# A change to a kernel

A Trainium2 kernel in raw Bass. Each change is traced through the code before it is run; then its result is given, and at the end why.

## The inputs

From the reference program:

~~~python
D_MODEL = 1024
BATCH = 1
SEQ = 256
DEPTH = 2
N_HEADS = 8
N_KV_HEADS = 2
HEAD_DIM = 64
ATTN_WIDTH = N_HEADS * HEAD_DIM
KV_WIDTH = N_KV_HEADS * HEAD_DIM
WINDOW = 128
ROT_DIM = HEAD_DIM // 4
ROPE_THETA = 500000.0
HGRN_HEADS = 4
HGRN_HEAD_DIM = 128
HGRN_WIDTH = HGRN_HEADS * HGRN_HEAD_DIM
CHUNK = 64
NORM_EPS = 1e-6
MASK_VALUE = -1e30
SPLITS = (ATTN_WIDTH, KV_WIDTH, KV_WIDTH, ATTN_WIDTH,
          HGRN_WIDTH, HGRN_WIDTH, HGRN_WIDTH, HGRN_WIDTH,
          D_MODEL, D_MODEL)
IN_WIDTH = 2 * ATTN_WIDTH + 2 * KV_WIDTH + 4 * HGRN_WIDTH + 2 * D_MODEL
DEPTH_2 = 1
N_ATT_HEADS = 8
ATT_WIDTH = N_ATT_HEADS * HEAD_DIM
Q_BLOCK = 128
CONV_WIDTH = 512
CONV_K = 3
N_GROUPS = 4
EXPERTS_PER_GROUP = 4
N_EXPERTS = N_GROUPS * EXPERTS_PER_GROUP
TOP_K_IN_GROUP = 2
D_EXPERT = 256
PLE_DIM = 256
EPS = 1e-6
NEG_INF = -1e30
PROJ_SIZES = (ATT_WIDTH, ATT_WIDTH, ATT_WIDTH, N_ATT_HEADS,
              CONV_WIDTH, CONV_WIDTH, CONV_WIDTH, D_MODEL, D_MODEL)
def setup_inputs(seed=0):
    out = dict(first_inputs(seed))
    for name, value in second_inputs(seed + 1).items():
        if name != "x":
            out[name + "_2"] = value
    return out
def setup_inputs(seed=0):
    import zlib
    import numpy as np
    out = dict(_drawn_inputs(seed))
    spreads = {}
    factors = {'attn_sinks': 8.0,
     'lb_logits': 6.515,
     'q_norm_g_2': 3.968,
     'k_norm_g_2': 4.785,
     'b_rg_2': 3.176,
     'b_re_2': 21.435,
     'ple_norm_g_2': 6.364}
    for name, (base, spread) in spreads.items():
        noise = np.random.default_rng([zlib.crc32(name.encode()), seed]).standard_normal(out[name].shape)
        drawn = base * np.exp(spread * noise) if base else spread * noise
        out[name] = __import__('jax').numpy.asarray(drawn.astype(out[name].dtype))
    for name, factor in factors.items():
        out[name] = (out[name] * factor).astype(out[name].dtype)
    return out
~~~

## The kernel

This version passes the check below. Parts that the changes do not touch are left out, as marked.

~~~python
from contextlib import ExitStack
import numpy as np
import concourse.bass as bass
from concourse import mybir
F32 = mybir.dt.float32
F32R = mybir.dt.float32r
I32 = mybir.dt.int32
U8 = mybir.dt.uint8
U32 = mybir.dt.uint32
ALU = mybir.AluOpType
ACT = mybir.ActivationFunctionType
AX = mybir.AxisListType.X
P = 128
TT = 2
D = 1024
HEAD = 64
KT = D // P
W = 512
RING = 3
# ... lines 20 to 44 left out
TM = T2 + NT2
EXPERTS = 16
STEPS = 16
# ... lines 48 to 54 left out
EXPERT_TILES = step_tiles()
AT_TILE = {key: TM + 1 + i for i, key in enumerate(EXPERT_TILES)}
TG = TM + 1 + len(EXPERT_TILES)
# ... lines 58 to 63 left out
def half(s):
# ... lines 65 to 68 left out
assert all(len(windows(s)) == 2 or BANKS[s] not in (BANKS[s - 1], BANKS[s + 1] if s + 1 < STEPS else None)
# ... lines 70 to 77 stand in the diff
LAST_PIECES = [(0, 0, W), (1, 0, W // 2), (1, W // 2, W)]
# ... lines 79 to 85 left out
def raw_slot(t):
    return t % RING if t < TM + RING else t - TM if t < TM + RAWS else raw_slot(t - RAWS)
# ... lines 88 to 97 left out
def loads_of(t):
    return sum(raw_slot(u) == raw_slot(t) for u in range(t + 1))
# ... lines 100 to 109 left out
        self.base = base
        self.first = first
        n = len(names)
        self.per = [(n + (p == first)) // 2 for p in range(2)]
    def turn(self, name, layer=0):
        i = self.names.index(name)
        pair = (self.first + i) % 2
        return pair, layer * self.per[pair] + self.base[pair] + i // 2 + 1
# ... lines 118 to 120 left out
    at, out = first, {}
# ... lines 122 to 127 left out
AUX2 = Turns(JOBS2, [AUX1.base[p] + 2 * AUX1.per[p] for p in range(2)], 1)
# ... lines 129 to 141 left out
def build(nc, A, out):
    ctx = ExitStack()
    with ctx:
# ... lines 145 to 148 left out
        raw = sb("raw", [P, RING, 2048])
# ... lines 150 to 153 left out
        hT_hi = sb("hT_hi", [P, KT, TT * P], F32R)
# ... lines 155 to 160 stand in the diff
        ga = sb("ga", [P, KT, TT * P])
# ... lines 162 to 180 left out
        ident = sb("ident", [P, P])
# ... lines 182 to 193 left out
        ones = sb("ones", [P, P])
# ... lines 195 to 205 left out
        bias = sb("bias", [P, 28])
        lower, lower_next = (sb(n, [P, 4])[:, :] for n in ("lower", "lower_next"))
        cT = sb("cT", [P, 256])
        one = sb("one", [P, 4])
        place = [arena]
        def late(name, shape, dt=F32, at=None):
            size = 4
            for n in shape[1:]:
                size *= n
            where = place[0] if at is None else at
            if at is None:
                place[0] += size
                assert place[0] <= arena_end
            return nc.alloc_sbuf_tensor_at("sb_" + name, shape, dt, offset=where)
        wf_hi, wf_lo = (late(f"wf_{n}", [P, KT, P], F32R, at=s_ring_at + i * 4 * KT * P) for i, n in enumerate(("hi", "lo")))
# ... lines 221 to 226 stand in the diff
        sil = late("sil", [P, 2, 2, 256])
        hid = late("hid", [P, 2, 2, 256])
        y_hi = [None, late("y1_hi", [P, D], F32R, at=pair_at)]
        y_lo = [None, late("y1_lo", [P, D], F32R, at=pair_at + 4 * D)]
        pick = late("pick", [P, TT, 256], F32R)
        pick_T = late("pick_T", [P, 2, 256], F32R)
        iota1 = late("iota1", [P, 256])
# ... lines 234 to 261 left out
        tri = sc128[:, 0:256]
# ... lines 263 to 268 left out
        wf_twice = wf[:, :, :].unsqueeze(2).broadcast_to([P, KT, 2, 8])
# ... lines 270 to 276 stand in the diff
        x_hi, x_lo = (t[:, :].rearrange("p (t k q) -> p t k q", t=TT, k=KT) for t in (w_hi3, w_lo3))
        def quarter(t, k):
            return t.rearrange("p (m k n) -> p k m n", m=2, k=4)[:, k]
        def part(first, *shape):
            n = 1
            for m in shape:
                n *= m
            out = small[:, first:first + n]
            if len(shape) == 2:
                return out.rearrange("p (a b) -> p a b", a=shape[0])
# ... lines 287 to 306 stand in the diff
        hid_half = [xm[:, 256 * i:256 * (i + 1)] for i in range(2)]
        low_factors = late("low_factors", [P, 24])[:, 0:17]
        all_ids = late("all_ids", [P, 256]).rearrange("p (j k n) -> p j k n", j=4, k=4)
        slot_id, group_id = part(764, 2), part(766, 4)
        not_below = part(774, 4, 4)
        def shifts_of(t):
            base = t[:, 0, 1:2]
            return bass.AP(tensor=base.tensor, offset=base.offset, ap=[list(base.ap[0]), [8, TT], [1, 4], [1, 4]])
        mm = [ctx.enter_context(nc.psum_tensor(f"mm{i}", [P, 1024], F32)) for i in range(2)]
        aux = [ctx.enter_context(nc.psum_tensor(f"aux{i}", [P, 1024], F32)) for i in range(2)]
# ... lines 317 to 322 left out
        def other_rows(w):
            return own_rows(1 - w)
# ... lines 325 to 331 left out
        raw_loaded = [sem(f"raw_loaded{i}") for i in range(RAWS)]
# ... lines 333 to 341 left out
        names = ("ident_ready", "iota_ready", "amask_ready", "cols_ready", "setup_pe", "lb_in", "lb_exp",
# ... lines 343 to 350 left out
                 "pT_lo_ready", "x_part", "wr_ready", "logits_T_ready", "logits_ready", "xT_ready", "x_hi_ready", "x_lo_ready", "router_ready", "shift_ready", "exp_ready", "use_ready", "use_counted",
                 "ffn_gain_in", "iota_done", "consts_ready", "ghot_ready", "rank_ready", "total_ready", "order_ready", "pick_ready", "slot_diag_ready",
# ... lines 353 to 359 stand in the diff
        def tile_width(tile):
# ... lines 361 to 370 left out
        def load_rows(engine, some, loaded):
            for name, src in some:
                a = COL_AT[name]
                dst = colrows[a:a + COL_COUNT[name], :]
                if src.shape[1] < P:
                    dst = dst.rearrange("r (two c) -> r two c", two=2)
                    src = src.unsqueeze(1).broadcast_to([1, 2, HEAD])
# ... lines 378 to 384 left out
        def _(sp):
            def load(t, halves, sofar):
                sp.wait_ge(lo_split, sofar + 1)
                sp.sem_inc(S["load_begun"], 1)
# ... lines 389 to 440 left out
            src = A["w_ple_2"].rearrange("(k p) n -> p k n", p=P)
# ... lines 442 to 445 left out
            for key in EXPERT_TILES:
                kind, s = key
                t = AT_TILE[key]
                if kind == "up0":
                    if s == 1:
                        sp.wait_ge(S["order_ready"], 2)
                    expert.append(sp.value_load(order_i[0:1, column(s):column(s) + 1], min_val=0, max_val=EXPERTS - 1))
                part = {"up0": 0, "up1": 1, "down": "down"}[kind]
                pieces = expert_halves(t, expert[s], part)
                if t == TM + 1:
                    sp.wait_ge(lo_split, RING + raw_before(t) + 1)
# ... lines 457 to 464 stand in the diff
                load_late(TG + i, halves(TG + i, tile))
            for i, (tt, a, b) in enumerate(OUT_PIECES):
                sp.wait_ge(S["final_ready"], i + 1)
                sp.dma_start(out[tt * P:(tt + 1) * P, a:b], x[:, tt, a:b]).then_inc(S["out_done"], 16)
            sp.wait_ge(S["out_done"], 16 * len(OUT_PIECES))
        @block.gpsimd
        def _(pool):
            angle_count = [0]
            def step(ins):
                angle_count[0] += 1
                ins.then_inc(S["angle_chain"], 1)
                pool.wait_ge(S["angle_chain"], angle_count[0])
# ... lines 477 to 511 left out
            for b in (1, 3):
                i = pool.affine_select(out=amask[:, b, :], in_=amask[:, b, :], compare_op=ALU.is_ge, fill=MASKED,
                                       base=0, pattern=[[-1, P]], channel_multiplier=1)
# ... lines 515 to 525 left out
            pool.memset(selneg, 0.0).then_inc(S["pool_chain"], 1)
            pool.memset(tri, 1.0).then_inc(S["pool_chain"], 1)
            pool.wait_ge(S["pool_chain"], 4)
            sel3 = selneg.rearrange("h (g c) -> h g c", g=8)
            pool.affine_select(out=sel3, in_=sel3, compare_op=ALU.not_equal, fill=-1.0, base=0,
                               pattern=[[-1, 8], [0, P]], channel_multiplier=1).then_inc(S["pool_chain"], 1)
            pool.wait_ge(S["pool_chain"], 5)
            pool.affine_select(out=sel3, in_=sel3, compare_op=ALU.not_equal, fill=-1.0, base=-64,
                               pattern=[[-1, 8], [0, P]], channel_multiplier=1).then_inc(S["selneg_ready"], 1)
            pool.affine_select(out=tri[:, 0:P], in_=tri[:, 0:P], compare_op=ALU.is_ge, fill=0.0, base=0,
                               pattern=[[1, P]], channel_multiplier=-1)
            pool.wait_ge(S["aT_lo_ready"], 5)
            pool.iota(counted[:, 0:256], pattern=[[1, 256]], base=1, channel_multiplier=0).then_inc(S["iota_done"], 1)
            pool.iota(counted[:, 256:258], pattern=[[P, 2]], base=1, channel_multiplier=1).then_inc(S["iota_done"], 1)
            pool.iota(counted[:, 280:344], pattern=[[1, 4], [4, 4], [1, 4]], base=1, channel_multiplier=0).then_inc(S["pool_chain"], 1)
            pool.wait_ge(S["pool_chain"], 6)
            pool.tensor_copy(next_ids.rearrange("p k n -> p (k n)"), counted[:, 280:344]).then_inc(S["pool_chain"], 1)
            pool.wait_ge(S["pool_chain"], 7)
# ... lines 544 to 552 left out
            pool.wait_ge(S["x_hi_ready"], 2)
# ... lines 554 to 560 stand in the diff
                                   ).then_inc(S["quarter_ready"], 1)
        @block.tensor
        def _(pe):
            pe.sem_inc(tile_done, RING)
            for p in range(2):
                pe.sem_inc(mm_free[p], 1)
                pe.sem_inc(aux_free[p], 1)
# ... lines 568 to 704 left out
            def pv(turn, u, n, vpart, shared):
                pe.wait_ge(S["pT_ready"], n * 3 + (u + 1))
                ps = begin(turn)
# ... lines 708 to 718 left out
                else:
                    for c in range(2):
                        for kt in range(2):
                            for odd in range(2):
                                i = 2 * c + odd
                                last = pe.matmul(ps[64 * odd:64 * odd + 64, c * P:(c + 1) * P], vpart(unit_heads(u)[i], kt),
                                                 p_of[:, 2 * i + kt, :], start=kt == 0, stop=kt == 1, skip_group_check=True)
                end(turn, last)
            def keep_busy(times):
                for i in range(times):
                    pe.matmul(aux[0][:, W:W + P], ident[:], ident[:], start=True, stop=True)
            pe.wait_ge(S["ident_ready"], 1)
            keep_busy(4)
            pe.wait_ge(in_norm_w, 16)
            pe.transpose(mm[1][:, 0:2 * KT], colrows[0:2 * KT, :], ident[0:2 * KT, 0:2 * KT]).then_inc(S["setup_pe"], 1)
            keep_busy(2)
            pe.wait_ge(in_x[0], 16)
            begin((1, 1))
            for k in range(4):
                for tt in range(TT):
                    last = pe.transpose(aux[1][:, k * 256 + tt * P:k * 256 + (tt + 1) * P], x[:, tt, k * P:(k + 1) * P], ident[:])
                if k == 1:
                    last.then_inc(S["x_half_T"], 1)
            end((1, 1), last)
            keep_busy(2)
            for L in range(2):
                def job(name):
                    return AUX1.turn(name, L)
                def level(j):
                    name = f"L{j}"
                    pe.wait_ge(S["W_ready"], level_count(j, L))
                    ps = begin(job(name))
# ... lines 751 to 926 left out
            def late_transposes():
                ps = begin(job("R1"))
# ... lines 929 to 936 left out
            def ranks():
                pe.wait_ge(S["ghot_ready"], 1)
                ps = aux[1]
# ... lines 940 to 953 stand in the diff
                pe.wait_ge(S["use_ready"], 2)
                ps = aux[0]
                pe.matmul(ps[:, W:W + 8], tri[:, 0:P], used_hot.rearrange("p t g -> p (t g)"), start=True, stop=False,
                          skip_group_check=True)
# ... lines 958 to 966 left out
            pe.wait_ge(lo_split, TM + RING + 1)
# ... lines 968 to 976 left out
            uses()
# ... lines 978 to 983 stand in the diff
            pe.wait_ge(S["x_lo_ready"], 3)
# ... lines 985 to 1006 left out
            def up(s, part):
# ... lines 1008 to 1028 left out
                for k in range(4):
# ... lines 1030 to 1035 left out
                    for w in windows(s):
# ... lines 1037 to 1040 left out
                        last = pe.matmul(dst, a_lo, q[0][:, k], start=False, stop=part == 1 and k == 3,
                                         skip_group_check=True)
                last.then_inc(tile_done, 1)
            def hidden_T(s):
                pe.wait_ge(S["hid_ready"], s + 1)
                if s >= 1:
                    pe.wait_ge(S["eT_lo_ready"], s)
                for k in range(2):
                    for w in windows(s):
                        last = pe.transpose(aux[1][:, W + k * 256 + w * P:W + k * 256 + (w + 1) * P],
                                            hid_of(s, w)[:, k * P:(k + 1) * P], ident[:])
                last.then_inc(S["eT_ready"], 1)
            def down(s):
                t = AT_TILE["down", s]
                pe.wait_ge(lo_split, nth_split(t) + RING + 1)
                pe.wait_ge(S["eT_lo_ready"], s + 1)
# ... lines 1057 to 1063 stand in the diff
                            last = products(mm[w][:, c * W:(c + 1) * W], lhs, k, w,
                                            [q[:, k, c * W:(c + 1) * W] for q in parts],
                                            s == 0 and k == 0, s == LAST_STEP[w] and k == 1)
                        if s == STEPS - 1 and c == 0:
                            last.then_inc(S["y_half"], 1)
                last.then_inc(tile_done, 1)
            for s in range(STEPS):
# ... lines 1071 to 1079 stand in the diff
            down(STEPS - 2)
            down(STEPS - 1)
            def scatter(w, c):
                bank = aux[0] if c == 0 else mm[0]
                pe.wait_ge(S["y_lo_ready"], 2 if w == 0 else 3 + c)
                for tt in range(TT):
                    for i, y in enumerate((y_hi[w], y_lo[w])):
                        last = pe.matmul(bank[:, tt * W:(tt + 1) * W], pick_T[:, w, tt * P:(tt + 1) * P],
                                         y[:, c * W:(c + 1) * W], start=w == 0 and i == 0, stop=w == 1 and i == 1,
                                         skip_group_check=True)
# ... lines 1090 to 1129 left out
        def _(act):
# ... lines 1131 to 1135 left out
            def link(ins):
                chain[0] += 1
                ins.then_inc(S["act_chain"], 1)
                act.wait_ge(S["act_chain"], chain[0])
# ... lines 1140 to 1419 left out
            def hi_late(t):
                act.wait_ge(raw_loaded[raw_slot(t)], 32 * loads_of(t))
                if split_before(t) is not None:
                    act.wait_ge(tile_done, RING + split_before(t) + 1)
                else:
                    act.wait_ge(S["gather_ready"], 4)
                act.activation(his[split_slot(t)], raws[raw_slot(t)], ACT.Copy).then_inc(hi_split, 1)
# ... lines 1427 to 1465 left out
            def high_quarter(t, k):
                ins = act.activation(quarter(his[split_slot(t)], k), quarter(raws[raw_slot(t)], k), ACT.Copy)
                ins.then_inc(S["quarter_hi"] if k < 3 else hi_split, 1)
# ... lines 1469 to 1473 left out
            gathered_high(0)
# ... lines 1475 to 1485 stand in the diff
            gathered_high(3)
            act.wait_ge(raw_loaded[raw_slot(TM + 2)], 32 * loads_of(TM + 2))
            act.wait_ge(tile_done, RING + split_before(TM + 2) + 1)
# ... lines 1489 to 1491 left out
            def silu(s):
                act.wait_ge(tile_done, RING + AT_TILE["up1", s] + 1)
                if whole(s):
                    w = half(s)
                    act.activation(sil[own_rows(w), s % 2, w, :], bank_of(s, w)[other_rows(w), 0:256], ACT.Silu,
                                   scale=low_factors[other_rows(w), 16:17]).then_inc(S["sil_ready"], 1)
                    return
                for w in windows(s):
                    ins = act.activation(sil[:, s % 2, w, :], bank_of(s, w)[:, 0:256], ACT.Silu, scale=slots[:, w, 16:17])
# ... lines 1501 to 1512 stand in the diff
                if w == 0:
                    act.wait_ge(tile_done, RING + AT_TILE["down", LAST_STEP[0]] + 1)
                act.activation(y_hi[w][:, cs], mm[w][:, cs], ACT.Copy).then_inc(S["y_hi_ready"], 1)
            def hi_until(s, done):
# ... lines 1517 to 1519 left out
            done = hi_until(0, 2)
            act.wait_ge(S["slots_taken"], 1)
            silu(0)
            for s in range(1, STEPS):
# ... lines 1524 to 1539 stand in the diff
                    act.wait_ge(S["tail_T_ready"], kk // 2 + 1)
                act.activation(hT_hi[:, kk, :], tail_T(kk), ACT.Copy, scale=gains_of("ple_norm")[:, kk:kk + 1]
                               ).then_inc(hT_hi_ready, 1)
            hi_late(TG + 3)
# ... lines 1544 to 1547 left out
            act.wait_ge(tile_done, TG + (RING + 2))
            for tt in range(TT):
                act.activation(pg[:, tt, 0:W], aux[0][:, tt * W:(tt + 1) * W], ACT.Sigmoid, scale=r[:, tt:tt + 1]
                               ).then_inc(S["pg_ready"], 1)
# ... lines 1552 to 1559 left out
        def _(dve):
            chain = [0]
            def link(ins):
                chain[0] += 1
                ins.then_inc(S["dve_chain"], 1)
                dve.wait_ge(S["dve_chain"], chain[0])
# ... lines 1566 to 1570 left out
            def tt_(out_, a, b, op):
                return dve.tensor_tensor(out_, a, b, op)
            def ts_(out_, a, s1, op0, s2=None, op1=None):
                if op1 is None:
                    return dve.tensor_scalar(out_, a, s1, None, op0)
                return dve.tensor_scalar(out_, a, s1, s2, op0, op1)
# ... lines 1577 to 1865 left out
                    dve.sem_inc(S["level_seen"], 1)
# ... lines 1867 to 2113 left out
            def constants():
# ... lines 2115 to 2120 left out
                for i in range(1, 4):
                    ins = dve.memset(not_below[:, i, 0:i], -0.5)
                link(ins)
                link(dve.memset(four_long, 1.0))
# ... lines 2125 to 2130 stand in the diff
                    ins = tt_(fold, fold, ident[:, 32 * j:32 * j + 20], ALU.add)
# ... lines 2132 to 2140 left out
            def split_low(t):
                dve.wait_ge(hi_split, nth_split(t) + RING + 1)
                tt_(los[split_slot(t)], raws[raw_slot(t)], his[split_slot(t)].bitcast(F32), ALU.subtract).then_inc(lo_split, 1)
# ... lines 2144 to 2149 left out
            dve.sem_inc(mm_free[1], 1)
# ... lines 2151 to 2155 left out
            dve.wait_ge(S["router_ready"], 1)
# ... lines 2157 to 2248 stand in the diff
                link(tt_(full2, is_at.unsqueeze(1).broadcast_to([P, TT, 4, 4]), ghot.unsqueeze(2).broadcast_to([P, TT, 4, 4]), ALU.mult))
                link(dve.tensor_reduce(at_hot, full2, AX, ALU.add))
                tt_(weights[:, :, 0:16].rearrange("p t (j k) -> p t j k", k=4), at_hot.unsqueeze(3).broadcast_to([P, TT, 4, 4]),
                    picked.unsqueeze(2).broadcast_to([P, TT, 4, 4]), ALU.mult)
# ... lines 2253 to 2260 left out
            def low_quarter(t, k):
                if k < 3:
                    dve.wait_ge(S["quarter_hi"], 3 * (t - TM - 1) + k + 1)
                else:
                    dve.wait_ge(hi_split, t + RING + 1)
                tt_(quarter(los[split_slot(t)], k), quarter(raws[raw_slot(t)], k), quarter(his[split_slot(t)], k).bitcast(F32), ALU.subtract
                    ).then_inc(S["quarter_lo"] if k < 3 else lo_split, 1)
# ... lines 2268 to 2270 left out
            for k in range(1, 4):
                low_quarter(TM + 1, k)
            gathered_low(2)
            gathered_low(3)
# ... lines 2275 to 2285 stand in the diff
            def hidden(s):
# ... lines 2287 to 2302 left out
                                                   op0=ALU.mult, op1=ALU.mult)
# ... lines 2304 to 2315 stand in the diff
                cs = slice(c * W, (c + 1) * W)
                dve.wait_ge(S["y_hi_ready"], 2 * w + c + 1)
                tt_(y_lo[w][:, cs], mm[w][:, cs], y_hi[w][:, cs].bitcast(F32), ALU.subtract).then_inc(S["y_lo_ready"], 1)
            def low_until(s, done):
# ... lines 2320 to 2327 stand in the diff
                hidden(s)
                if s == 1:
# ... lines 2330 to 2343 stand in the diff
                bank = (aux[0] if c == 0 else mm[0])[:, :].rearrange("p (t n) -> p t n", t=TT)
                tt_(xs, xs, bank[:, :, 256 * m:256 * (m + 1)], ALU.add).then_inc(x_ready, 1)
# ... lines 2346 to 2386 left out
~~~

## The check

Each version is built for the chip and then run in the instruction-level simulator with its race detector on. The run must end, and the outputs must be finite and agree with the reference within bounds. A version can fail by a data race, a semaphore race, a deadlock, NaN or inf, wrong values, a read of memory that it has not written, or a refusal by the build. The simulator fills memory that was never written with NaN and refuses most reads of bytes that still belong to an earlier tile. The race detector takes semaphore waits and drains, with what follows from them, as order. Queue order serves between TensorE's matmuls and transposes, except in the row-tile case below; on another engine it does not order a compute instruction's write after an earlier compute instruction's read, whatever the distance. It also counts as data races, when nothing orders them, two engines on one PSUM bank and 32-partition quadrant, reads included; two matmuls from different row tiles of one tiling mode into one bank and quadrant; and two Pool instructions in which different Q7 cores both read or both write the same 16 partitions, the cores being counted from each operand's start partition. A wait on an engine's compute instruction covers its earlier compute instructions. Most reads of SBUF or PSUM bytes last written under another tensor's name are refused, padding included.

## Change 1, to the kernel above

~~~diff
--- before.py
+++ after.py
@@ -70,8 +70,8 @@
            for s in range(1, STEPS))
 assert all(len(windows(s)) == 1 or BANKS[s - 1] in (None, 2) and BANKS[s + 1] == 2
            for s in range(1, STEPS - 1)) and BANKS[1] == 2
-SPLITS_BEFORE = [5, 7, 8, 10, 12, 14, 15, 18, 20, 23, 25, 27, 31, 32, 34, 37]
-RAWS = 5
+SPLITS_BEFORE = [5, 7, 8, 10, 12, 14, 15, 18, 20, 23, 25, 27, 31, 32, 34, 36]
+RAWS = 6
 LAST_STEP = [max(s for s in range(STEPS) if w in windows(s)) for w in range(2)]
 WHOLE_TILES = [AT_TILE["up%d" % part, s] for s in range(STEPS) if half(s) is not None for part in range(2)]
 EXPERT_SPLITS = [t for t in range(TM + 1, TG) if t not in WHOLE_TILES]
@@ -155,6 +155,7 @@
         hT_lo = sb("hT_lo", [P, KT, TT * P], F32R)
         aT_hi = sb("aT_hi", [P, 4, TT * P], F32R)
         aT_lo = sb("aT_lo", [P, 4, TT * P], F32R)
+        bT_at = (nc.sbuf_base + 31) // 32 * 32
         bT_hi = sb("bT_hi", [P, 4, TT * P], F32R)
         bT_lo = sb("bT_lo", [P, 4, TT * P], F32R)
         arena = (nc.sbuf_base + 31) // 32 * 32
@@ -221,6 +222,7 @@
         w_hi3 = late("w_hi3", [P, 2048], F32R)
         w_lo3 = late("w_lo3", [P, 2048], F32R)
         raw3 = late("raw3", [P, 2048])
+        raw5 = late("raw5", [P, 2048], at=bT_at)
         pl_t = late("pl_t", [P, TT, D])
         pg_t = late("pg_t", [P, TT, D])
         pair_at = place[0]
@@ -270,7 +272,7 @@
         p_tok = g[:, :, 0:256]
         logits_T = E[1][:, 512:512 + 256]
         pl, pg = pl_t, pg_t
-        raws = [raw[:, i, :] for i in range(RING)] + [raw3[:, :], pg_t[:, :, :].rearrange("p t n -> p (t n)")]
+        raws = [raw[:, i, :] for i in range(RING)] + [raw3[:, :], pg_t[:, :, :].rearrange("p t n -> p (t n)"), raw5[:, :]]
         his = [w_hi[:, i, :] for i in range(RING)] + [w_hi3[:, :]]
         los = [w_lo[:, i, :] for i in range(RING)] + [w_lo3[:, :]]
         xT = raw3[:, :].rearrange("p (k t) -> p k t", k=KT)
@@ -287,20 +289,26 @@
             if len(shape) == 3:
                 return out.rearrange("p (a b c) -> p a b c", a=shape[0], b=shape[1])
             return out
+        eT = [[a[:, 2 * i:2 * i + 2, :] for a in (aT_hi, aT_lo)] for i in range(2)]
         order_i = counted[:, 264:280]
-        logits, chosen, differs, over = part(0, TT, 20), part(40, TT, 4, 4), part(72, TT, 4, 4), part(104, TT, 4, 4)
-        picked, place_of, taken_of, used_of = part(136, TT, 4), part(144, TT, 4), part(152, TT, 4, 4), part(184, TT, 4, 4)
-        by_use, least_use, least, used = part(216, 4, 4), part(232, 4), part(236, 4, 4), part(252, TT)
+        logits, place_of, first_use = part(0, 5, TT, 4), part(40, 8, 4), part(72, 4, 4)
+        by_size_first, codes, keys, four_sizes = part(88, 4, 4), part(104, 4, 4), part(120, 4), part(124, 4)
+        picked, minus_one, taken_of, used_of = part(136, TT, 4), part(144, 8), part(152, 4, TT, 4), part(184, 4, TT, 4)
+        by_use, least_use, least, reverse = part(216, 4, 4), part(232, 4), part(236, 4, 4), part(128, TT, 4)
         used_hot, behind, pair_exps, least_of = part(254, TT, 4), part(262, TT, 4), part(270, TT, 4), part(278, TT, 4)
-        next_ids, of_first, ids_first, one_more = part(286, 4, 16), part(350, 4, 4), part(366, 4, 16), part(430, 4)
-        top, ghot = part(440, 10), part(790, TT, 4)
+        next_ids, ids = part(286, 4, 16), part(366, 4, 4)
+        top, hot_flat = part(440, 10), part(790, 8)
+        ghot = hot_flat.rearrange("p (g t) -> p t g", g=4)
         unequal, shifted, exps_ = part(836, 4), part(450, 40), part(490, 40)
+        sq_c = part(350, 4, 2)
         sq_a, sq_b, is_at = part(534, 4, 4), part(550, 4, 4), part(566, 4, 4)
         by_size, place_key, before = part(582, 4), part(586, 4), part(594, 4)
+        differs, over = (late(n, [P, 128]).rearrange("p (a b c) -> p a b c", a=8, b=4) for n in ("differs", "over"))
         firsts, firsts_so_far, four_long = (part(804 + 8 * i, 8) for i in range(3))
         fold = part(844, 20)
         slot_of_g, slot_of, share, both = part(598, TT, 4), part(606, TT), part(608, TT), part(610, TT)
         of_all = late("of_all", [P, 64]).rearrange("p (j g e) -> p j g e", j=4, g=4)
+        by_expert = part(616, 4, TT, 4)
         full, full2, four_twice, at_hot = part(616, TT, 4, 4), part(648, TT, 4, 4), part(680, TT, 8), part(864, TT, 4)
         weights, slots = part(696, TT, 17), part(730, 2, 17)
         hT_quarter = [xm[:, 512 + 512 * i:1024 + 512 * i].rearrange("p (k n) -> p k n", k=KT) for i in range(2)]
@@ -353,7 +361,7 @@
                  "weights_ready", "slots_ready", "slots_taken", "gather_ready", "ple_done", "ple_taken",
                  "pick_T_ready", "quarter_ready", "sil_ready", "hid_ready", "eT_ready", "eT_hi_ready", "eT_lo_ready", "y_hi_ready", "y_lo_ready",
                  "scatter_ready", "y_half", "tail_T_ready", "pg_half",
-                 "pg_ready", "final_ready", "out_done", "selneg_ready", "setup_chain", "angle_chain", "level_seen", "load_begun", "first_loaded0", "first_loaded1", "quarter_hi", "quarter_lo", "half_loaded0", "half_loaded1", "first_quarter", "x_half_T", "half_hi", "half_lo",
+                 "pg_ready", "final_ready", "out_done", "selneg_ready", "setup_chain", "angle_chain", "level_seen", "load_begun", "sizes_ready", "places_ready", "quarter_hi", "quarter_lo", "half_loaded0", "half_loaded1", "first_quarter", "x_half_T", "half_hi", "half_lo",
                  "dve_chain", "act_chain", "pool_chain")
         S = {n: sem(n) for n in names}
         block = ctx.enter_context(nc.Block())
@@ -457,8 +465,7 @@
                     for half in range(2):
                         for dst, src in pieces:
                             c = slice(half * W, (half + 1) * W)
-                            sp.dma_start(dst[:, c], src[:, c]).then_inc(S["first_loaded%d" % half], 16)
-                    sp.sem_inc(raw_loaded[raw_slot(t)], 32)
+                            sp.dma_start(dst[:, c], src[:, c]).then_inc(raw_loaded[raw_slot(t)] if half else S["half_loaded0"], 16)
                 else:
                     load_late(t, pieces)
             for i, tile in enumerate(group_tiles("w_pg_2", 0, W, KT) + group_tiles("w_pg_2", W, W, KT)):
@@ -554,7 +561,25 @@
             late_low(0)
             pool.wait_ge(S["x_hi_ready"], 3)
             late_low(1)
+            pool.wait_ge(S["sizes_ready"], 1)
+            pool.tensor_scalar(keys, by_size, 3.0, -3.0, ALU.is_equal, ALU.mult)
+            pool.tensor_tensor(four_sizes, unequal, group_id, ALU.add).then_inc(S["pool_chain"], 1)
+            pool.wait_ge(S["pool_chain"], 8)
+            pool.tensor_tensor(place_key, keys, by_size, ALU.add).then_inc(S["pool_chain"], 1)
+            pool.wait_ge(S["pool_chain"], 9)
+            pool.tensor_tensor(sq_b, place_key.unsqueeze(1).broadcast_to([P, 4, 4]), place_key.unsqueeze(2).broadcast_to([P, 4, 4]),
+                               ALU.subtract).then_inc(S["pool_chain"], 1)
+            pool.wait_ge(S["pool_chain"], 10)
+            pool.tensor_scalar(sq_b, sq_b, 0.0, None, ALU.is_lt).then_inc(S["pool_chain"], 1)
+            pool.wait_ge(S["pool_chain"], 11)
+            pool.tensor_tensor(sq_b, sq_b, four_sizes.unsqueeze(1).broadcast_to([P, 4, 4]), ALU.mult).then_inc(S["pool_chain"], 1)
+            pool.wait_ge(S["pool_chain"], 12)
+            pool.tensor_tensor(sq_c, sq_b[:, :, 0:2], sq_b[:, :, 2:4], ALU.add).then_inc(S["pool_chain"], 1)
+            pool.wait_ge(S["pool_chain"], 13)
+            pool.tensor_tensor(before, sq_c[:, :, 0], sq_c[:, :, 1], ALU.add).then_inc(S["places_ready"], 1)
             pool.wait_ge(hT_lo_ready, 7 * KT)
+            for w in range(2):
+                pool.memset(hid_half[w][other_rows(w), :], 0.0)
             for w, after, c in ((1, 1, slice(192, 256)), (0, 6, slice(0, 64))):
                 pool.wait_ge(S["hid_ready"], after)
                 pool.tensor_tensor(hT_quarter[w], hT_hi[:, :, c].bitcast(F32), hT_lo[:, :, c].bitcast(F32), ALU.add
@@ -940,14 +965,15 @@
                 pe.matmul(ps[:, 16:20], ones[:], ghot[:, 0, :], start=True, stop=False)
                 pe.matmul(ps[:, 16:20], ones[:], ghot[:, 1, :], start=False, stop=True).then_inc(S["total_ready"], 1)
                 ps = aux[0]
-                pe.matmul(ps[:, 0:8], tri[:, 0:P], ghot.rearrange("p t g -> p (t g)"), start=True, stop=False,
+                pe.matmul(ps[:, 0:8], ones[:], minus_one, start=True, stop=False, skip_group_check=True)
+                pe.matmul(ps[:, 0:8].rearrange("p (t g) -> p t g", t=TT), tri[:, 0:P], ghot, start=False, stop=False,
                           skip_group_check=True)
                 pe.matmul(ps[:, 4:8], ones[:], ghot[:, 0, :], start=False, stop=True, skip_group_check=True
                           ).then_inc(S["rank_ready"], 1)
             def uses():
                 pe.wait_ge(S["use_ready"], 1)
                 for tt in range(TT):
-                    last = pe.matmul(aux[1][:, W:W + 16], ones[:], taken_of[:, tt].rearrange("p g e -> p (g e)"),
+                    last = pe.matmul(aux[1][:, W:W + 16].rearrange("p (g e) -> p g e", e=4), ones[:], taken_of[:, :, tt],
                                      start=tt == 0, stop=tt == 1)
                 last.then_inc(S["use_counted"], 1)
             def used_ranks():
@@ -978,6 +1004,7 @@
             ple(1, 0, 1)
             ple(1, 1, 0)
             used_ranks()
+            keep_busy(4)
             ple(1, 1, 1).then_inc(tile_done, 1)
             pe.wait_ge(S["pick_ready"], 2)
             pe.wait_ge(S["x_hi_ready"], 3)
@@ -1057,7 +1084,7 @@
                 if s == 0:
                     pe.wait_ge(S["pick_T_ready"], 1)
                 parts = tile_parts(t, D)
-                lhs = bT if s % 2 else aT
+                lhs = eT[s % 2]
                 for w in windows(s):
                     for c in range(2):
                         for k in range(2):
@@ -1071,9 +1098,11 @@
                 if s == 1:
                     slot_products()
                 up(s, 0)
-                if s >= 1:
+                if s >= 2:
                     hidden_T(s - 1)
                 up(s, 1)
+                if s == 1:
+                    hidden_T(0)
                 if s >= 2:
                     down(s - 2)
             hidden_T(STEPS - 1)
@@ -1475,11 +1504,11 @@
             act.wait_ge(S["shift_ready"], 1)
             act.activation(exps_[:, :], shifted[:, :], ACT.Exp).then_inc(S["exp_ready"], 1)
             act.wait_ge(tile_done, RING + split_before(TM + 1) + 1)
-            act.wait_ge(S["first_loaded0"], 32)
+            act.wait_ge(S["half_loaded0"], 16 * 3 + 32)
             high_quarter(TM + 1, 0)
             gathered_high(1)
             high_quarter(TM + 1, 1)
-            act.wait_ge(S["first_loaded1"], 32)
+            act.wait_ge(raw_loaded[raw_slot(TM + 1)], 32 * loads_of(TM + 1))
             high_quarter(TM + 1, 2)
             high_quarter(TM + 1, 3)
             gathered_high(2)
@@ -1501,12 +1530,12 @@
                 ins.then_inc(S["sil_ready"], 1)
             def eT_part(t, s):
                 if len(windows(s)) == 2:
-                    return t[:, 0:2, :].rearrange("p a b -> p (a b)"), aux[1][:, W:2 * W]
+                    return t.rearrange("p a b -> p (a b)"), aux[1][:, W:2 * W]
                 c = slice(0, P) if windows(s) == (0,) else slice(P, 2 * P)
-                return t[:, 0:2, c], aux[1][:, W:2 * W].rearrange("p (a b) -> p a b", a=2)[:, :, c]
+                return t[:, :, c], aux[1][:, W:2 * W].rearrange("p (a b) -> p a b", a=2)[:, :, c]
             def eT_high(s):
                 act.wait_ge(S["eT_ready"], s + 1)
-                dst, src = eT_part(bT_hi if s % 2 else aT_hi, s)
+                dst, src = eT_part(eT[s % 2][0], s)
                 act.activation(dst, src, ACT.Copy).then_inc(S["eT_hi_ready"], 1)
             def y_high(w, c):
                 cs = slice(c * W, (c + 1) * W)
@@ -1524,16 +1553,17 @@
                 done = hi_until(s, done)
                 eT_high(s - 1)
                 silu(s)
+            hi_late(AT_TILE["down", STEPS - 2])
             hi_late(AT_TILE["down", STEPS - 1])
             eT_high(STEPS - 1)
             for c in range(2):
                 y_high(0, c)
             hi_late(TG)
-            hi_late(TG + 1)
             act.wait_ge(S["y_half"], 1)
             y_high(1, 0)
             act.wait_ge(tile_done, RING + AT_TILE["down", 15] + 1)
             y_high(1, 1)
+            hi_late(TG + 1)
             hi_late(TG + 2)
             for kk in range(KT):
                 if kk % 2 == 0:
@@ -2125,6 +2155,8 @@
                 link(dve.memset(four_long.rearrange("p (t n) -> p t n", t=TT)[:, :, 0:1], 0.0))
                 dve.wait_ge(in_small, 16 * 5)
                 dve.memset(wr[:, :, 20:32], 0.0)
+                dve.memset(minus_one, -1.0 / P)
+                ts_(codes.rearrange("p g e -> p (g e)"), next_ids[:, 0], -8192.0, ALU.add)
                 tt_(fold, ident[:, 0:20], ident[:, 32:52], ALU.add)
                 link(tt_(wr[:, :, 0:20], wr[:, :, 0:20], gains_of("ffn_norm").unsqueeze(2).broadcast_to([P, KT, 20]), ALU.mult))
                 for j in (2, 3):
@@ -2157,92 +2189,85 @@
             dve.tensor_copy(logits_T, aux[AUX2.turn("R0")[0]][:, 0:256]).then_inc(S["logits_T_ready"], 1)
             dve.wait_ge(S["logits_ready"], 1)
             for tt in range(TT):
-                ins = dve.scalar_tensor_tensor(out=logits[:, tt, :], in0=aux[AUX2.turn("R0")[0]][:, W + 32 * tt:W + 32 * tt + 20],
-                                               scalar=r[:, tt:tt + 1], in1=bias[:, 8:28], op0=ALU.mult, op1=ALU.add)
+                ins = dve.scalar_tensor_tensor(
+                    out=logits[:, :, tt, :],
+                    in0=aux[AUX2.turn("R0")[0]][:, W + 32 * tt:W + 32 * tt + 20].rearrange("p (s f) -> p s f", f=4),
+                    scalar=r[:, tt:tt + 1], in1=bias[:, 8:28].rearrange("p (s f) -> p s f", f=4), op0=ALU.mult, op1=ALU.add)
             link(ins)
-            fives = logits.rearrange("p t (s f) -> p (t s) f", f=4)
+            fives = logits.rearrange("p s t f -> p (s t) f")
             link(dve.tensor_reduce(top, fives, AX, ALU.max))
-            top_group = top.rearrange("p (t s) -> p t s", t=TT)[:, :, 0:1].broadcast_to([P, TT, 4])
-            link(tt_(firsts.rearrange("p (t n) -> p t n", t=TT), logits[:, :, 0:4], top_group, ALU.is_equal))
+            link(tt_(firsts.rearrange("p (t n) -> p t n", t=TT), logits[:, 0], top[:, 0:TT].unsqueeze(2).broadcast_to([P, TT, 4]),
+                     ALU.is_equal))
             link(dve.tensor_tensor_scan(firsts_so_far, four_long, firsts, 0.0, ALU.mult, ALU.add))
-            dve.scalar_tensor_tensor(out=ghot.rearrange("p t n -> p (t n)"), in0=firsts_so_far, scalar=1.0, in1=firsts,
-                                     op0=ALU.is_equal, op1=ALU.mult).then_inc(S["ghot_ready"], 1)
-            dve.wait_ge(S["ghot_ready"], 1)
-            hot_by_expert = ghot.unsqueeze(3).broadcast_to([P, TT, 4, 4])
-            by_group = logits[:, :, 4:20].rearrange("p t (g e) -> p t g e", e=4)
-            link(tt_(chosen, by_group, hot_by_expert, ALU.mult))
-            link(dve.tensor_reduce(picked, chosen.rearrange("p t g e -> p t e g"), AX, ALU.add))
-            link(tt_(differs, picked.unsqueeze(2).broadcast_to([P, TT, 4, 4]), picked.unsqueeze(3).broadcast_to([P, TT, 4, 4]),
+            dve.scalar_tensor_tensor(out=ghot, in0=firsts_so_far.rearrange("p (t n) -> p t n", t=TT), scalar=1.0,
+                                     in1=firsts.rearrange("p (t n) -> p t n", t=TT), op0=ALU.is_equal, op1=ALU.mult
+                                     ).then_inc(S["ghot_ready"], 1)
+            by_group = logits[:, 1:5].rearrange("p g t e -> p (g t) e")
+            link(tt_(differs, by_group.unsqueeze(2).broadcast_to([P, 8, 4, 4]), by_group.unsqueeze(3).broadcast_to([P, 8, 4, 4]),
                      ALU.subtract))
             link(dve.scalar_tensor_tensor(out=over, in0=differs, scalar=1e30,
-                                          in1=not_below.unsqueeze(1).broadcast_to([P, TT, 4, 4]), op0=ALU.mult, op1=ALU.is_gt))
+                                          in1=not_below.unsqueeze(1).broadcast_to([P, 8, 4, 4]), op0=ALU.mult, op1=ALU.is_gt))
             link(dve.tensor_reduce(place_of, over, AX, ALU.add))
-            for tt in range(TT):
-                ins = dve.scalar_tensor_tensor(out=taken_of[:, tt], in0=place_of[:, tt:tt + 1, :].broadcast_to([P, 4, 4]), scalar=2.0,
-                                               in1=hot_by_expert[:, tt], op0=ALU.is_lt, op1=ALU.mult)
-            ins.then_inc(S["use_ready"], 1)
+            dve.wait_ge(S["ghot_ready"], 1)
+            dve.scalar_tensor_tensor(out=taken_of.rearrange("p g t e -> p (g t) e"), in0=place_of, scalar=2.0,
+                                     in1=hot_flat.unsqueeze(2).broadcast_to([P, 8, 4]), op0=ALU.is_lt, op1=ALU.mult
+                                     ).then_inc(S["use_ready"], 1)
             totals = aux[1][:, 16:20]
             dve.wait_ge(S["total_ready"], 1)
             link(dve.scalar_tensor_tensor(out=unequal, in0=totals, scalar=4.0, in1=group_id, op0=ALU.mult, op1=ALU.subtract))
-            of_g = unequal.unsqueeze(2).broadcast_to([P, 4, 4])
-            of_h = unequal.unsqueeze(1).broadcast_to([P, 4, 4])
-            link(tt_(sq_a, of_h, of_g, ALU.is_ge))
-            link(dve.tensor_reduce(by_size, sq_a, AX, ALU.add))
-            link(tt_(is_at, by_size.unsqueeze(1).broadcast_to([P, 4, 4]), iota1[:, 0:4].unsqueeze(2).broadcast_to([P, 4, 4]),
-                     ALU.is_equal))
+            link(tt_(sq_a, unequal.unsqueeze(1).broadcast_to([P, 4, 4]), unequal.unsqueeze(2).broadcast_to([P, 4, 4]), ALU.is_ge))
+            dve.tensor_reduce(by_size, sq_a, AX, ALU.add).then_inc(S["sizes_ready"], 1)
+            dve.wait_ge(S["sizes_ready"], 1)
+            link(dve.scalar_tensor_tensor(out=by_size_first, in0=by_size.unsqueeze(2).broadcast_to([P, 4, 4]), scalar=8192.0, in1=codes,
+                                          op0=ALU.mult, op1=ALU.add))
             dve.wait_ge(S["use_counted"], 1)
-            link(dve.scalar_tensor_tensor(out=by_use, in0=aux[1][:, W:W + 16].rearrange("p (g e) -> p g e", e=4), scalar=4.0,
-                                          in1=group_id.unsqueeze(1).broadcast_to([P, 4, 4]), op0=ALU.mult, op1=ALU.add))
+            uses = aux[1][:, W:W + 16].rearrange("p (g e) -> p g e", e=4)
+            link(dve.scalar_tensor_tensor(out=first_use, in0=uses, scalar=16.0, in1=by_size_first, op0=ALU.mult, op1=ALU.add))
+            link(dve.tensor_reduce(order_i[:, 0:1], first_use.rearrange("p g e -> p (g e)"), AX, ALU.min))
+            dve.tensor_scalar(order_i[:, 0:1], order_i[:, 0:1], 15, None, ALU.bitwise_and).then_inc(S["order_ready"], 1)
+            link(dve.scalar_tensor_tensor(out=by_use, in0=uses, scalar=16.0, in1=codes, op0=ALU.mult, op1=ALU.add))
             link(dve.tensor_reduce(least_use, by_use, AX, ALU.min))
             link(tt_(least, by_use, least_use.unsqueeze(2).broadcast_to([P, 4, 4]), ALU.is_equal))
-            link(tt_(of_first, is_at[:, 0, :].unsqueeze(2).broadcast_to([P, 4, 4]), least, ALU.mult))
-            link(tt_(ids_first, next_ids, of_first.rearrange("p g e -> p (g e)").unsqueeze(1).broadcast_to([P, 4, 16]), ALU.mult))
-            link(dve.tensor_reduce(one_more, ids_first, AX, ALU.add))
-            dve.tensor_copy(order_i[:, 0:4], one_more).then_inc(S["order_ready"], 1)
-            link(tt_(used_of, taken_of, least.unsqueeze(1).broadcast_to([P, TT, 4, 4]), ALU.mult))
-            link(dve.tensor_reduce(used, used_of.rearrange("p t g e -> p t (g e)"), AX, ALU.add))
-            tt_(used_hot, ghot, used.unsqueeze(2).broadcast_to([P, TT, 4]), ALU.mult).then_inc(S["use_ready"], 1)
-            link(dve.scalar_tensor_tensor(out=place_key, in0=by_size, scalar=3.0, in1=by_size, op0=ALU.not_equal, op1=ALU.mult))
-            link(tt_(sq_b, place_key.unsqueeze(1).broadcast_to([P, 4, 4]), place_key.unsqueeze(2).broadcast_to([P, 4, 4]), ALU.is_lt))
-            link(tt_(sq_b, sq_b, totals.unsqueeze(1).broadcast_to([P, 4, 4]), ALU.mult))
-            link(dve.tensor_reduce(before, sq_b, AX, ALU.add))
-            link(ts_(one_more, totals, 1.0, ALU.add))
+            link(tt_(used_of, taken_of, least.unsqueeze(2).broadcast_to([P, 4, TT, 4]), ALU.mult))
+            dve.tensor_reduce(used_hot.rearrange("p t g -> p g t"), used_of, AX, ALU.add).then_inc(S["use_ready"], 1)
             dve.wait_ge(S["rank_ready"], 1)
-            link(tt_(behind, one_more.unsqueeze(1).broadcast_to([P, TT, 4]), aux[0][:, 0:8].rearrange("p (t n) -> p t n", t=TT),
-                     ALU.subtract))
-            link(dve.scalar_tensor_tensor(out=behind, in0=used.unsqueeze(2).broadcast_to([P, TT, 4]), scalar=0.0, in1=behind,
-                                          op0=ALU.is_equal, op1=ALU.mult))
-            link(tt_(behind, behind, before.unsqueeze(1).broadcast_to([P, TT, 4]), ALU.add))
+            link(dve.scalar_tensor_tensor(out=reverse, in0=aux[0][:, 0:8].rearrange("p (t n) -> p t n", t=TT), scalar=-1.0,
+                                          in1=totals.unsqueeze(1).broadcast_to([P, TT, 4]), op0=ALU.mult, op1=ALU.add))
+            dve.wait_ge(S["use_ready"], 2)
+            link(dve.scalar_tensor_tensor(out=behind, in0=used_hot, scalar=0.0, in1=reverse, op0=ALU.is_equal, op1=ALU.mult))
+            dve.wait_ge(S["places_ready"], 1)
+            link(dve.scalar_tensor_tensor(out=behind, in0=before.unsqueeze(1).broadcast_to([P, TT, 4]), scalar=0.25, in1=behind,
+                                          op0=ALU.mult, op1=ALU.add))
             dve.wait_ge(S["use_counted"], 2)
             link(tt_(slot_of_g, aux[0][:, W:W + 8].rearrange("p (t n) -> p t n", t=TT), behind, ALU.add))
             link(tt_(slot_of_g, slot_of_g, ghot, ALU.mult))
             link(dve.tensor_reduce(slot_of, slot_of_g, AX, ALU.add))
             for tt in range(TT):
                 ts_(pick[:, tt, :], iota1[:], slot_of[:, tt:tt + 1], ALU.is_equal).then_inc(S["pick_ready"], 1)
+            link(tt_(is_at, by_size.unsqueeze(1).broadcast_to([P, 4, 4]), iota1[:, 0:4].unsqueeze(2).broadcast_to([P, 4, 4]),
+                     ALU.is_equal))
             link(tt_(of_all, is_at.unsqueeze(3).broadcast_to([P, 4, 4, 4]), least.unsqueeze(1).broadcast_to([P, 4, 4, 4]), ALU.mult))
-            for j in range(1, 4):
+            for j in range(4):
                 ins = tt_(all_ids[:, j], next_ids, of_all[:, j].rearrange("p g e -> p (g e)").unsqueeze(1).broadcast_to([P, 4, 16]),
                           ALU.mult)
             link(ins)
-            link(dve.tensor_reduce(ids_first.rearrange("p k n -> p (k n)")[:, 0:12].rearrange("p (j k) -> p j k", j=3),
-                                   all_ids[:, 1:4], AX, ALU.add))
-            dve.tensor_copy(order_i[:, 4:16], ids_first.rearrange("p k n -> p (k n)")[:, 0:12]).then_inc(S["order_ready"], 1)
+            link(dve.tensor_reduce(ids, all_ids, AX, ALU.add))
+            dve.tensor_copy(order_i[:, 1:16], ids.rearrange("p j k -> p (j k)")[:, 1:16]).then_inc(S["order_ready"], 1)
             tt_(shifted.rearrange("p (s f) -> p s f", f=4), fives, top.unsqueeze(2).broadcast_to([P, 10, 4]), ALU.subtract
                 ).then_inc(S["shift_ready"], 1)
-            ex = exps_.rearrange("p (t s f) -> p t s f", t=TT, f=4)
+            ex = exps_.rearrange("p (s t f) -> p s t f", t=TT, f=4)
             def expert_weights():
                 dve.wait_ge(S["exp_ready"], 1)
-                link(tt_(full, ex[:, :, 1:5, :], hot_by_expert, ALU.mult))
-                link(dve.tensor_reduce(picked, full.rearrange("p t g e -> p t e g"), AX, ALU.add))
-                link(dve.scalar_tensor_tensor(out=pair_exps, in0=place_of, scalar=2.0, in1=picked, op0=ALU.is_lt, op1=ALU.mult))
-                link(dve.tensor_reduce(share, ex[:, :, 0, :], AX, ALU.add))
+                link(tt_(by_expert, ex[:, 1:5], taken_of, ALU.mult))
+                link(dve.tensor_reduce(pair_exps, by_expert.rearrange("p g t e -> p t e g"), AX, ALU.add))
+                link(dve.tensor_reduce(share, ex[:, 0], AX, ALU.add))
                 link(dve.tensor_reduce(both, pair_exps, AX, ALU.add))
                 link(tt_(share, share, both, ALU.mult))
                 link(dve.reciprocal(share, share))
                 link(tt_(share, share, r[:, :], ALU.mult))
                 link(tt_(four_twice.rearrange("p t (i e) -> p t i e", i=2), pair_exps.unsqueeze(2).broadcast_to([P, TT, 2, 4]),
                          share.unsqueeze(2).unsqueeze(3).broadcast_to([P, TT, 2, 4]), ALU.mult))
-                link(tt_(full2, least.unsqueeze(1).broadcast_to([P, TT, 4, 4]), hot_by_expert, ALU.mult))
+                link(tt_(full2, least.unsqueeze(1).broadcast_to([P, TT, 4, 4]), ghot.unsqueeze(3).broadcast_to([P, TT, 4, 4]), ALU.mult))
                 link(dve.tensor_reduce(least_of, full2.rearrange("p t g e -> p t e g"), AX, ALU.add))
                 link(tt_(full, shifts_of(four_twice), least_of.unsqueeze(2).broadcast_to([P, TT, 4, 4]), ALU.mult))
                 link(dve.tensor_reduce(picked, full, AX, ALU.add))
@@ -2275,11 +2300,8 @@
             for k in range(4):
                 low_quarter(TM + 2, k)
             expert_weights()
-            for t in EXPERT_SPLITS[2:SPLITS_BEFORE[0]]:
-                split_low(t)
+            split_low(TM + 3)
             dve.wait_ge(S["slots_ready"], 1)
-            for w in range(2):
-                dve.memset(hid_half[w][other_rows(w), :], 0.0)
             dve.tensor_copy(low_factors[:, :], aux[1][:, W + 64:W + 81])
             link(dve.tensor_copy(slots, aux[1][:, W:W + 64].rearrange("p (w n) -> p w n", w=2)[:, :, 0:17]))
             dve.sem_inc(S["slots_taken"], 1)
@@ -2304,12 +2326,12 @@
                 ins.then_inc(S["hid_ready"], 1)
             def eT_part(t, s):
                 if len(windows(s)) == 2:
-                    return t[:, 0:2, :].rearrange("p a b -> p (a b)"), aux[1][:, W:2 * W]
+                    return t.rearrange("p a b -> p (a b)"), aux[1][:, W:2 * W]
                 c = slice(0, P) if windows(s) == (0,) else slice(P, 2 * P)
-                return t[:, 0:2, c], aux[1][:, W:2 * W].rearrange("p (a b) -> p a b", a=2)[:, :, c]
+                return t[:, :, c], aux[1][:, W:2 * W].rearrange("p (a b) -> p a b", a=2)[:, :, c]
             def eT_rest(s):
                 dve.wait_ge(S["eT_hi_ready"], s + 1)
-                lo_, hi_ = (bT_lo, bT_hi) if s % 2 else (aT_lo, aT_hi)
+                hi_, lo_ = eT[s % 2]
                 dst, src = eT_part(lo_, s)
                 tt_(dst, src, eT_part(hi_, s)[0].bitcast(F32), ALU.subtract).then_inc(S["eT_lo_ready"], 1)
             def y_low(w, c):
@@ -2320,8 +2342,9 @@
                 for t in EXPERT_SPLITS[done:SPLITS_BEFORE[s]]:
                     split_low(t)
                 return SPLITS_BEFORE[s]
-            done = SPLITS_BEFORE[0]
+            split_low(TM + 4)
             hidden(0)
+            done = 4
             for s in range(1, STEPS):
                 done = low_until(s, done)
                 eT_rest(s - 1)
@@ -2330,14 +2353,15 @@
                     for w in range(2):
                         ins = ts_(pick_T[:, w, :], mm[0][:, 0:256], slot_id[:, w:w + 1], ALU.is_equal)
                     ins.then_inc(S["pick_T_ready"], 1)
+            split_low(AT_TILE["down", STEPS - 2])
+            eT_rest(STEPS - 1)
             split_low(AT_TILE["down", STEPS - 1])
-            eT_rest(STEPS - 1)
             for c in range(2):
                 y_low(0, c)
             split_low(TG)
-            split_low(TG + 1)
             for c in range(2):
                 y_low(1, c)
+            split_low(TG + 1)
             def add_piece(c, m):
                 dve.wait_ge(S["scatter_ready"], c + 1)
                 xs = x[:, :, c * W + 256 * m:c * W + 256 * (m + 1)]
~~~

### Trace

1. Hunks in order.
 - `RAWS` becomes 6 and the last `SPLITS_BEFORE` becomes 36.
 - `raw5` is laid at `bT_at`.
 - `eT` is two halves of `aT_hi`/`aT_lo`.
 - The router scratch in `small` is laid out again, and `differs`/`over` become late tensors.
 - `first_loaded0/1` give way to `half_loaded0` and `raw_loaded`; `sizes_ready` and `places_ready` are new.
 - Pool gains the place arithmetic and the two `hid_half` memsets.
 - PE gains the `minus_one` matmul, strided operands, `keep_busy(4)` and a later `hidden_T(0)`.
 - DVE reorders splits at both ends and ACT at the end, and the DVE router is rewritten.

2. Does `raw5` fit, and is bT free? `bT_hi` and `bT_lo` are 4*256*4 = 4096 bytes each, 8192 together, and `raw5` is 2048*4 = 8192. Slot 5 is first `TM+5`, issued after the SP wait for `order_ready` 2. That count follows the logits, hence the projections of layer 1. The tile is written and read under the name `raw5`. Other late users of bT would be in lines left out.

3. Does slot 4, `pg_t`, meet the pg output? There are 48 expert tiles, so `TG = TM+49`. Under RAWS = 6, TG..TG+3 have offsets 49, 50, 51, 52, which give slots of offsets 1, 2, 3, 4. So `TG+3` now lies in `pg_t`; earlier it was `TG`. ACT runs `hi_late(TG + 3)` before writing pg. The DVE low split must also be done; pg takes `scale=r[:, tt:tt + 1]`, and the wait for `r` and the DVE tail are left out. The printed lines leave this open and decide nothing.

4. Are the load counts right? For `TM+1` the half 0 pieces give 2*16 = 32 on `half_loaded0`, and ACT waits for 48+32. The half 1 pieces give 32 on `raw_loaded`, which matches 32 per load. Removing the explicit `sem_inc` of 32 keeps the count. The earlier 48 is set in lines left out.

5. Split ranks at the start: ACT does ranks 2, 3, 4 through `hi_until(0, 2)`. DVE does `split_low(TM + 3)` and `split_low(TM + 4)`, ranks 2 and 3, then `hidden(0)`, then ranks 4, 5, 6 from `done = 4`. PE runs up(1,0), up(1,1) on ranks 2 and 3, then `hidden_T(0)`, which needs hid_ready 1. `up(2,0)` needs rank 4, which DVE reaches before `eT_rest(0)`. No cycle. A middle trip, s = 8, does `hi_until` on ACT and `low_until` on DVE, both to 20.

6. At the end: the loop stops at rank 35, then ranks 36 and 37 on ACT wait for tiles four ranks back, all before `down(14)`. DVE does low 36, `eT_rest(15)`, low 37. `eT_hi_ready` 16 comes after ACT's two splits. TG and TG+1 have the same order on both engines around `y_high(1, .)` and `y_low(1, .)`. The counts meet.

7. Does `eT` get overwritten early? `eT_high(s)` writes half s%2 after `hidden_T(s)`, and `down(s-2)` stands before that on PE. Two 256-wide rows are contiguous, so the flattening holds.

8. Router values: `by_size_first` is by_size*8192 + code - 8192. For the largest group that is the code, and 16*uses is at most 4096, so the min picks that group. `bitwise_and` 15 keeps the id. `keys` gives -3 where by_size is 3, so place_key is 0, as the old product gave. `four_sizes` is 4 times the total, undone by 0.25. The `minus_one` matmul adds 128 * (-1/128) = -1, so `reverse` is total + 1 - rank, the old value. `least` still has one hit per group.

9. Pool chain: the waits run 8, 9, 10, 11, 12, 13 after increments of one each, and `keys` is covered by the next increment. `by_size` and `unequal` come under `sizes_ready`. `before` reaches DVE by `places_ready`. These operands are all in SBUF.

10. The moved memsets: `pool.memset(hid_half[w][other_rows(w), :], 0.0)` for w = 0, 1, with no increment. The body of `own_rows` is left out, but `sil[own_rows(w), ...]` read from `bank_of(s, w)[other_rows(w), ...]` and the 64-column quarters point to two 64-row halves. One memset then starts at partition 64. Earlier uses of `xm`: the wait for `hT_lo_ready` 7*KT is after gathering, and `places_ready` leads through DVE to it, so the older `before` write is ordered.

11. Are the zeros there for the reader? PE's transposes of a half step come after `quarter_ready`, whose producer is a later Pool instruction; the detector counts earlier ones on that engine. That side closes.

12. What separates the memsets from the next Pool instruction? `pool.wait_ge(S["hid_ready"], after)` with after = 1. That semaphore is raised by `hidden(0)` on DVE, and the DVE lines printed before it wait for nothing from these memsets. Then `pool.tensor_tensor(hT_quarter[w], ...)` writes 128 partitions from partition 0. Counted from start partition, core 0 writes 64-79 in the memset from 64, and core 4 writes 64-79 in the tensor_tensor. The columns differ (0:512 against 512:1536), but the check names the 16 partitions. The Trainium skill, GPSIMD Engine Reference, says consecutive Pool instructions are no barrier between the Q7 cores. On DVE, where these memsets were, the rule did not apply. No `pool_chain` wait was moved or added with them.

13. Weighing: values, split ranks and waits close. The `pg_t` overlap of step 3 and the late state of bT hang on unseen lines. The memset from partition 64 against the full-width `hT_quarter` write has no order in the printed code and is the same on every schedule. The forecast is a data race between Pool instructions; the remaining doubt is the unseen row helper.

Verdict before the run: it fails with a data race (chance of passing: 37 in 100).

### Result

The version was refused by the build.

~~~text
AssertionError: scalar_tensor_tensor: in0 and in1 cannot both be in PSUM; an instruction reads at most one non-scalar input from PSUM (copy one to SBUF first)
  line 2408, in kernel: build(nc, A, out[0])
  line 1589, in build: @block.vector
  line 2234, in _: link(dve.scalar_tensor_tensor(out=reverse, in0=aux[0][:, 0:8].rearrange("p (t n) -> p t n", t=TT), scalar=-1.0,
~~~

## Trying a fix

The refusal names line 2234, in the block of line 1589: the `scalar_tensor_tensor` that writes `reverse`. Its `in0` is `aux[0][:, 0:8]`, the ranks, and its `in1` is `totals`, which is `aux[1][:, 16:20]`. Both are PSUM tensors; the quoted source line is cut before `in1`. The old code first made `one_more` in SBUF; the rewrite of `behind` into `reverse` dropped that copy. The repair needs the totals in SBUF, elementwise beside the ranks. Copying them into `reverse` itself needs no scratch, and doing it before `unequal` lets that `link` order it. `unequal`, `first_use`, `by_use` and `slot_of_g` each take one PSUM input. Step 12's unordered Pool memsets are a separate fault behind this one; two `pool_chain` increments and a wait for 15 order them.

~~~diff
--- before.py
+++ after.py
@@ -580,5 +580,6 @@
             pool.wait_ge(hT_lo_ready, 7 * KT)
             for w in range(2):
-                pool.memset(hid_half[w][other_rows(w), :], 0.0)
+                pool.memset(hid_half[w][other_rows(w), :], 0.0).then_inc(S["pool_chain"], 1)
+            pool.wait_ge(S["pool_chain"], 15)
             for w, after, c in ((1, 1, slice(192, 256)), (0, 6, slice(0, 64))):
                 pool.wait_ge(S["hid_ready"], after)
@@ -2215,4 +2216,5 @@
             totals = aux[1][:, 16:20]
             dve.wait_ge(S["total_ready"], 1)
+            dve.tensor_copy(reverse, totals.unsqueeze(1).broadcast_to([P, TT, 4]))
             link(dve.scalar_tensor_tensor(out=unequal, in0=totals, scalar=4.0, in1=group_id, op0=ALU.mult, op1=ALU.subtract))
             link(tt_(sq_a, unequal.unsqueeze(1).broadcast_to([P, 4, 4]), unequal.unsqueeze(2).broadcast_to([P, 4, 4]), ALU.is_ge))
@@ -2233,5 +2235,5 @@
             dve.wait_ge(S["rank_ready"], 1)
             link(dve.scalar_tensor_tensor(out=reverse, in0=aux[0][:, 0:8].rearrange("p (t n) -> p t n", t=TT), scalar=-1.0,
-                                          in1=totals.unsqueeze(1).broadcast_to([P, TT, 4]), op0=ALU.mult, op1=ALU.add))
+                                          in1=reverse, op0=ALU.mult, op1=ALU.add))
             dve.wait_ge(S["use_ready"], 2)
             link(dve.scalar_tensor_tensor(out=behind, in0=used_hot, scalar=0.0, in1=reverse, op0=ALU.is_equal, op1=ALU.mult))
~~~

The instruction now reads ranks from PSUM and totals from SBUF, and still gives total + 1 - rank. The copy reads the same bank as `unequal`, right before it, so no PSUM order is added. `pool_chain` stands at 13 before the memsets, so 15 is reached without any other engine. What remains is what the refusal hid: the late bytes of bT under `raw5`, the `pg_t` reuse, and the new router and split orders. These rest partly on left-out lines and hold the chance near even. Chance of passing: 60 in 100.

The patched version failed with a data race.

~~~text
PsumBankConflict: PSUM bank conflict (core 0): DVE READ(aux0) and the earlier PE WRITE(aux0) both use PSUM bank 5, partitions 0-31, and nothing orders them: the earlier instruction is PE instruction #3332 and engine DVE is only synchronized with PE instructions through #3328. Two engines may not access one 2048-byte PSUM bank within the same 32-partition quadrant at the same time, reads included and whether or not their bytes overlap (here partitions 0-127 on PE and 0-127 on DVE): the bank is one single-ported RAM per partition and the hardware does not arbitrate. On trn2 the NEFF runs to completion and NRT reports TRAINIUM_NC_ERROR_TYPE_PSUM_COLLISION (NRT_EXEC_COMPLETED_WITH_ERR, code 1004), a colliding read can return corrupted data and a colliding Activation or DVE write is mostly dropped; measured for every pairing of a PE write, an Activation read or write and a DVE read or write in one block, clean across quadrants and across banks. Order the two with a semaphore wait, or put them on different banks. (neuron-cc's scheduler fences such pairs, in a pass concourse does not run; T
~~~

### A second try, on top of the first

The build now accepts the kernel: the first fault is gone and another one that it hid shows, not the Pool one guarded. With `mm` and `aux` of two banks each, bank 5 is likely columns W:2W of `aux[0]`. There `used_ranks()` writes columns W:W+8 and `slot_of_g` reads them after `use_counted` 2. The change put `keep_busy(4)` next, which writes `aux[0][:, W:W + P]` with `start=True`. PE instruction #3332 lies four past #3328, as the four fillers do, and they would overwrite the ranks besides. The read comes before `pick_ready`; PE waits for that only after `ple(1, 1, 1)`. A repair must keep PE off bank 5 until then. The fillers' product is read nowhere and the line is itself the fault, so it goes. The other `keep_busy` calls shown are old. The message is cut after this.

~~~diff
--- before.py
+++ after.py
@@ -1006,5 +1006,4 @@
             ple(1, 1, 0)
             used_ranks()
-            keep_busy(4)
             ple(1, 1, 1).then_inc(tile_done, 1)
             pe.wait_ge(S["pick_ready"], 2)
~~~

After `used_ranks()` PE goes straight to `ple(1, 1, 1)`, as before the change, so bank 5 holds the ranks until DVE has read them. The fillers raise no semaphore, so no count moves. The risk is in what this race hid: the moved first splits, `raw5` over bT, the `pg_t` reuse near the end, and left-out waits there. The Pool memsets are already ordered. That leaves the odds somewhat better than even. Chance of passing: 66 in 100.

The patched version passed the check.

The run bears out both patches together: the build accepts the copy and no bank conflict is left. It was not run on a chip, and the Pool wait for 15 was never tested alone. The patch cures the faults. It gives up the four fillers that kept PE busy there; filling another bank, such as columns from W of `aux[1]`, is a likely alternative, since the result of `uses()` has been read by then. It was not run, and it rests on `ple` keeping nothing in that bank, in lines left out. The rest of the change stands.

## Why change 1 failed

A Vector instruction may take at most one tensor input from PSUM, as the Trainium skill's page PSUM, Partial Sum Buffer, states; a view or a broadcast moves no bytes. Before the change `one_more` put one input in SBUF. The second rule is that TensorE may not write a PSUM bank while another engine reads the same quadrant of it. Before the change nothing on PE wrote that bank between the ranks and their reader.

On a chip. The build refuses this version, so no program exists and nothing reaches a chip.

The trace in hindsight. Step 8 went wrong. It checked the `reverse` line for value only, "the old value", and never asked where its two inputs lie. The line `totals = aux[1][:, 16:20]` stands nineteen lines above it and names the second PSUM operand. Step 9 checked placement only for the Pool operands.

Step 1 lists `keep_busy(4)`, but no step traced where it writes or who still reads those columns. The run after the first try failed on it, so step 13's claim that the values and waits close was false on both: nothing orders the fillers after the read, and they overwrite the ranks that it needs.

Step 12's suspicion is separate and no run shows it: the build stopped first, and both patches carry a guard. By the check's counting it stands: core 0 of the memset from partition 64, a start that rests on an unseen helper, and core 4 of the full write share partitions 64-79. In the patched version both memsets raise `pool_chain` and Pool waits for 15. A build refusal comes before any race, so the forecast in step 13 was wrong too.

To carry over. When a rewrite fuses Vector steps and drops a copy out of PSUM, resolve each tensor input of the fused instruction through its aliases to its memory, and count those in PSUM, before checking its values. Trace filler matmuls like any other write: name their bank and its pending readers.
